# Spatial-gate bias in `branches`: from an accumulating TensorE matmul to a GpSimd product and a VectorE add

A Trainium2 kernel in raw Bass, reviewed for correctness before it was run.

## The reference

~~~python
import jax, jax.numpy as jnp
from jax import lax
import numpy as np
D_MODEL = 2048
BATCH = 1
SEQ = 128
DEPTH = 1
DEC_BATCH = 1
DEC_SEQ = 512
PAST_LEN = 128
GRID_W = 64
N_MOD = 6
EPS = 1e-6
DN_HEADS = 8
DN_DK = 128
DN_DV = 128
DN_CHUNK = 64
CONV_K = 3
QK_W = DN_HEADS * DN_DK
V_W = DN_HEADS * DN_DV
GM_GROUPS = 8
GM_CH = 128
GM_WIDTH = GM_GROUPS * GM_CH
GM_CHUNK = 128
N_IN = 2 * QK_W + 2 * V_W + 4 * DN_HEADS + 2 * GM_WIDTH + 2 * D_MODEL
PEER_HEADS = 8
PEER_NKEYS = 128
PEER_EXPERTS = PEER_NKEYS * PEER_NKEYS
PEER_DKEY = 256
PEER_TOPK = 16
PEER_TOKEN_BLOCK = 128
kernel_name = "hybrid_deltanet_gmlp_peer_diffusion_step"
def rmsnorm(x, w):
    xf = x.astype(jnp.float32)
    y = xf * lax.rsqrt(jnp.mean(xf * xf, axis=-1, keepdims=True) + EPS)
    return (y * w.astype(jnp.float32)).astype(x.dtype)
def l2norm(x):
    xf = x.astype(jnp.float32)
    return (xf * lax.rsqrt(jnp.sum(xf * xf, axis=-1, keepdims=True) + EPS)).astype(x.dtype)
def split_last(a, sizes):
    return jnp.split(a, np.cumsum(sizes)[:-1].tolist(), axis=-1)
def grid_pos_embed(T, dtype):
    rows = T // GRID_W
    r, col = jnp.meshgrid(jnp.arange(rows, dtype=jnp.float32), jnp.arange(GRID_W, dtype=jnp.float32), indexing='ij')
    quarter = D_MODEL // 4
    freq = 1.0 / (10000.0 ** (jnp.arange(quarter, dtype=jnp.float32) / quarter))
    def enc(p):
        ang = p.reshape(-1, 1) * freq
        return jnp.concatenate([jnp.sin(ang), jnp.cos(ang)], axis=-1)
    return jnp.concatenate([enc(r), enc(col)], axis=-1).astype(dtype)
def adaln(cond, w_mod, b_mod):
    m = jax.nn.silu(cond) @ w_mod + b_mod
    return m.reshape(cond.shape[0], N_MOD, D_MODEL)
def short_conv(x, w):
    C = x.shape[-1]
    return lax.conv_general_dilated(x, w[:, None, :].astype(x.dtype), window_strides=(1,),
                                    padding=[(CONV_K // 2, CONV_K // 2)],
                                    dimension_numbers=('NWC', 'WIO', 'NWC'), feature_group_count=C)
def gated_delta_chunked(q, k, v, g, beta, s0):
    B, T, H, _ = q.shape
    n = T // DN_CHUNK
    f32 = jnp.float32
    def to_chunks(a):
        a = a.astype(f32).reshape((B, n, DN_CHUNK, H) + a.shape[3:])
        return jnp.moveaxis(a, (1, 3), (0, 2))
    qc = to_chunks(q) * (DN_DK ** -0.5)
    kc = to_chunks(k)
    vc = to_chunks(v)
    bc = to_chunks(beta)
    gc = jnp.cumsum(to_chunks(g), axis=-1)
    idx = jnp.arange(DN_CHUNK)
    causal = idx[:, None] >= idx[None, :]
    strict = idx[:, None] > idx[None, :]
    decay = jnp.exp(jnp.where(causal, gc[..., :, None] - gc[..., None, :], -jnp.inf))
    kb = kc * bc[..., None]
    m = jnp.where(strict, jnp.einsum('nbhid,nbhjd->nbhij', kb, kc) * decay, 0.0)
    tri = m + jnp.eye(DN_CHUNK, dtype=f32)
    rhs = jnp.concatenate([vc * bc[..., None], kb * jnp.exp(gc)[..., None]], axis=-1)
    sol = lax.linalg.triangular_solve(tri, rhs, left_side=True, lower=True, unit_diagonal=True)
    u_c, w_c = sol[..., :DN_DV], sol[..., DN_DV:]
    qk = jnp.einsum('nbhid,nbhjd->nbhij', qc, kc) * decay
    def step(S, xs):
        qi, ki, ui, wi, gi, qki = xs
        v_new = ui - jnp.einsum('bhcd,bhde->bhce', wi, S)
        o = (jnp.einsum('bhcd,bhde->bhce', qi * jnp.exp(gi)[..., None], S)
             + jnp.einsum('bhij,bhje->bhie', qki, v_new))
        glast = gi[..., -1]
        S = (S * jnp.exp(glast)[..., None, None]
             + jnp.einsum('bhcd,bhce->bhde', ki * jnp.exp(glast[..., None] - gi)[..., None], v_new))
        return S, o
    S, o = lax.scan(step, s0.astype(f32), (qc, kc, u_c, w_c, gc, qk))
    o = jnp.moveaxis(o, (0, 2), (1, 3)).reshape(B, T, H, DN_DV)
    return o.astype(v.dtype), S.astype(v.dtype)
def chunk_spatial_gate(u, vg, norm_w, w_s, b_s):
    B, T, _ = u.shape
    n = T // GM_CHUNK
    u = jax.nn.gelu(u)
    vg = rmsnorm(jax.nn.gelu(vg), norm_w).reshape(B, n, GM_CHUNK, GM_GROUPS, GM_CH)
    mixed = jnp.einsum('gts,bnsgc->bntgc', w_s, vg) + b_s.T[None, None, :, :, None]
    return u * mixed.reshape(B, T, GM_WIDTH)
def peer(h, w_query, sub_keys, expert_u, expert_v):
    B, T, D = h.shape
    q = jnp.einsum('btd,dhk->bthk', h, w_query).reshape(B, T, PEER_HEADS, 2, PEER_DKEY // 2)
    s = jnp.einsum('bthpk,hpnk->bthpn', q, sub_keys)
    sv, si = lax.top_k(s, PEER_TOPK)
    cand = (sv[..., 0, :, None] + sv[..., 1, None, :]).reshape(B, T, PEER_HEADS, PEER_TOPK * PEER_TOPK)
    cidx = (si[..., 0, :, None] * PEER_NKEYS + si[..., 1, None, :]).reshape(B, T, PEER_HEADS, PEER_TOPK * PEER_TOPK)
    best, pos = lax.top_k(cand, PEER_TOPK)
    eidx = jnp.take_along_axis(cidx, pos, axis=-1)
    gates = jax.nn.softmax(best.astype(jnp.float32), axis=-1).astype(h.dtype)
    nb = (B * T) // PEER_TOKEN_BLOCK
    hb = h.reshape(nb, PEER_TOKEN_BLOCK, D)
    ib = eidx.reshape(nb, PEER_TOKEN_BLOCK, PEER_HEADS * PEER_TOPK)
    gb = gates.reshape(nb, PEER_TOKEN_BLOCK, PEER_HEADS * PEER_TOPK)
    def block(args):
        hx, ix, gx = args
        act = jax.nn.gelu(jnp.einsum('nd,ned->ne', hx, expert_u[ix]))
        return jnp.einsum('ne,ned->nd', act * gx, expert_v[ix])
    return lax.map(block, (hb, ib, gb)).reshape(B, T, D)
def trunk_layer(x, mod, s0, lp):
    B, T, _ = x.shape
    sh1, sc1, gt1, sh2, sc2, gt2 = [mod[:, i, None, :] for i in range(N_MOD)]
    h = rmsnorm(x, lp['norm_mix']) * (1 + sc1) + sh1
    proj = h @ lp['w_in']
    qkv, z, bf, bb, af, ab, u, vg, ga, gb = split_last(
        proj, [2 * QK_W + V_W, V_W, DN_HEADS, DN_HEADS, DN_HEADS, DN_HEADS, GM_WIDTH, GM_WIDTH, D_MODEL, D_MODEL])
    qkv = jax.nn.silu(short_conv(qkv, lp['conv_w']))
    q, k, v = split_last(qkv, [QK_W, QK_W, V_W])
    q = l2norm(q.reshape(B, T, DN_HEADS, DN_DK))
    k = l2norm(k.reshape(B, T, DN_HEADS, DN_DK))
    v = v.reshape(B, T, DN_HEADS, DN_DV)
    beta = jax.nn.sigmoid(jnp.stack([bf, bb], 0).astype(jnp.float32))
    a = jnp.stack([af, ab], 0).astype(jnp.float32)
    g = (-jnp.exp(lp['dn_a_log'].astype(jnp.float32))[:, None, None, :]
         * jax.nn.softplus(a + lp['dn_dt_bias'].astype(jnp.float32)[:, None, None, :]))
    o_f, s_f = gated_delta_chunked(q, k, v, g[0], beta[0], s0[:, 0])
    flip = lambda t: jnp.flip(t, axis=1)
    o_b, s_b = gated_delta_chunked(flip(q), flip(k), flip(v), flip(g[1]), flip(beta[1]), s0[:, 1])
    o = o_f + flip(o_b)
    o = rmsnorm(o, lp['dn_norm']) * jax.nn.silu(z.reshape(B, T, DN_HEADS, DN_DV))
    p_a = o.reshape(B, T, V_W) @ lp['w_branch_a']
    p_b = chunk_spatial_gate(u, vg, lp['gm_norm'], lp['gm_w_s'], lp['gm_b_s']) @ lp['w_branch_b']
    merged = jax.nn.sigmoid(ga) * p_a + jax.nn.sigmoid(gb) * p_b
    x = x + gt1 * (merged @ lp['w_out'])
    h2 = rmsnorm(x, lp['norm_ffn']) * (1 + sc2) + sh2
    x = x + gt2 * peer(h2, lp['peer_w_query'], lp['peer_sub_keys'], lp['peer_u'], lp['peer_v'])
    return x, jnp.stack([s_f, s_b], axis=1)
def setup_inputs(seed: int = 0) -> dict:
    key = jax.random.key(seed)
    ks = jax.random.split(key, 32)
    f32 = jnp.float32
    L, D = DEPTH, D_MODEL
    nrm = lambda k, shape, scale: jax.random.normal(k, shape, f32) * scale
    dt = jnp.exp(jax.random.uniform(ks[11], (L, 2, DN_HEADS), f32, np.log(1e-3), np.log(1e-1)))
    return {
        'x_prompt': nrm(ks[0], (BATCH, SEQ, D), 1.0),
        'x_sample': nrm(ks[1], (DEC_BATCH, DEC_SEQ, D), 1.0),
        'state_delta': nrm(ks[2], (DEC_BATCH, DEPTH, 2, DN_HEADS, DN_DK, DN_DV), DN_DK ** -0.5),
        'c': nrm(ks[3], (DEC_BATCH, D), 1.0),
        'c_ctx': nrm(ks[4], (D,), 1.0),
        'w_mod': nrm(ks[5], (L, D, N_MOD * D), D ** -0.5),
        'b_mod': nrm(ks[6], (L, N_MOD * D), 0.02),
        'norm_mix': 1.0 + nrm(ks[7], (L, D), 0.02),
        'w_in': nrm(ks[8], (L, D, N_IN), D ** -0.5),
        'conv_w': nrm(ks[9], (L, CONV_K, 2 * QK_W + V_W), CONV_K ** -0.5),
        'dn_a_log': jnp.log(jax.random.uniform(ks[10], (L, 2, DN_HEADS), f32, 1.0, 16.0)),
        'dn_dt_bias': dt + jnp.log(-jnp.expm1(-dt)),
        'dn_norm': 1.0 + nrm(ks[12], (L, DN_DV), 0.02),
        'gm_norm': 1.0 + nrm(ks[13], (L, GM_WIDTH), 0.02),
        'gm_w_s': nrm(ks[14], (L, GM_GROUPS, GM_CHUNK, GM_CHUNK), GM_CHUNK ** -0.5),
        'gm_b_s': 1.0 + nrm(ks[15], (L, GM_GROUPS, GM_CHUNK), 0.02),
        'w_branch_a': nrm(ks[16], (L, V_W, D), V_W ** -0.5),
        'w_branch_b': nrm(ks[17], (L, GM_WIDTH, D), GM_WIDTH ** -0.5),
        'w_out': nrm(ks[18], (L, D, D), D ** -0.5),
        'norm_ffn': 1.0 + nrm(ks[19], (L, D), 0.02),
        'peer_w_query': nrm(ks[20], (L, D, PEER_HEADS, PEER_DKEY), D ** -0.5),
        'peer_sub_keys': nrm(ks[21], (L, PEER_HEADS, 2, PEER_NKEYS, PEER_DKEY // 2), (PEER_DKEY // 2) ** -0.5),
        'peer_u': nrm(ks[22], (L, PEER_EXPERTS, D), D ** -0.5),
        'peer_v': nrm(ks[23], (L, PEER_EXPERTS, D), PEER_HEADS ** -0.5),
        'norm_final': 1.0 + nrm(ks[24], (D,), 0.02),
    }
def reference(x_prompt, x_sample, state_delta, c, c_ctx, w_mod, b_mod, norm_mix, w_in, conv_w,
              dn_a_log, dn_dt_bias, dn_norm, gm_norm, gm_w_s, gm_b_s, w_branch_a, w_branch_b, w_out,
              norm_ffn, peer_w_query, peer_sub_keys, peer_u, peer_v, norm_final):
    xp = x_prompt
    xs = x_sample + grid_pos_embed(x_sample.shape[1], x_sample.dtype)[None]
    ctx_s0 = jnp.zeros((x_prompt.shape[0], 2, DN_HEADS, DN_DK, DN_DV), x_prompt.dtype)
    new_states = []
    for l in range(DEPTH):
        lp = {
            'norm_mix': norm_mix[l], 'w_in': w_in[l], 'conv_w': conv_w[l], 'dn_a_log': dn_a_log[l],
            'dn_dt_bias': dn_dt_bias[l], 'dn_norm': dn_norm[l], 'gm_norm': gm_norm[l], 'gm_w_s': gm_w_s[l],
            'gm_b_s': gm_b_s[l], 'w_branch_a': w_branch_a[l], 'w_branch_b': w_branch_b[l], 'w_out': w_out[l],
            'norm_ffn': norm_ffn[l], 'peer_w_query': peer_w_query[l], 'peer_sub_keys': peer_sub_keys[l],
            'peer_u': peer_u[l], 'peer_v': peer_v[l],
        }
        mod_ctx = adaln(c_ctx[None, :], w_mod[l], b_mod[l])
        mod_lat = adaln(c, w_mod[l], b_mod[l])
        xp, st = trunk_layer(xp, mod_ctx, ctx_s0, lp)
        new_states.append(st)
        xs, _ = trunk_layer(xs, mod_lat, state_delta[:, l], lp)
    y_prompt = rmsnorm(xp, norm_final)
    y_sample = rmsnorm(xs, norm_final)
    new_state_delta = jnp.stack(new_states, axis=1)
    return (y_prompt, y_sample, new_state_delta)
_drawn_inputs = setup_inputs
def setup_inputs(seed=0):
    import zlib
    import numpy as np
    out = dict(_drawn_inputs(seed))
    spreads = {}
    factors = {'dn_norm': 22.505,
     'gm_norm': 20.016,
     'gm_b_s': 22.832,
     'norm_ffn': 10.89,
     'norm_final': 8.146}
    for name, (base, spread) in spreads.items():
        noise = np.random.default_rng([zlib.crc32(name.encode()), seed]).standard_normal(out[name].shape)
        drawn = base * np.exp(spread * noise) if base else spread * noise
        out[name] = __import__('jax').numpy.asarray(drawn.astype(out[name].dtype))
    for name, factor in factors.items():
        out[name] = (out[name] * factor).astype(out[name].dtype)
    return out
~~~

## The kernel before

This version passed the check below.

Parts that the change does not touch are left out, as marked.

~~~python
import math
from contextlib import ExitStack
import numpy as np
import concourse.bass as bass
from concourse import mybir
from concourse.alu_op_type import AluOpType as ALU
ACT = mybir.ActivationFunctionType
AX_X = mybir.AxisListType.X
F32 = mybir.dt.float32
I32 = mybir.dt.int32
U32 = mybir.dt.uint32
P = 128
D = 2048
KD = D // P
NB = 5
NT = NB * P
LAT = NT - P
H = 8
HD = H * P
NMOD = 6
TOPK = 16
NKEYS = 128
EPS = 1e-6
COL = 512
TILE = 2048
LEVELS = 7
BIG = 1e30
LOWEST = -3.0e38
FULL = 4
FEW = 4
PAIRS = FULL * 16 + (16 - FULL) * FEW
SH1, SC1, GT1, SH2, SC2, GT2 = range(NMOD)
M_FIRST = 2 * D // COL
M_REST = 4 * D // COL
M_VECTOR = range(6, 12)
PICKS = P
DENSE = 224
SPARE = 2 * P - DENSE
PARTS = P // SPARE
HALF = 64
TOKENS = 8
GROUPS = DENSE // TOKENS
PASSES = (((0, 8), (8, 8)), ((0, 8), (8, 4), (12, 4)))
ROWS = 3 * 2 * PICKS + 2 * PICKS // PARTS
# ... lines 45 to 60 left out
def wide(ap, n):
    return ap.unsqueeze(2).to_broadcast([P, ap.shape[1], n])
def over(ap, n):
    return ap.unsqueeze(1).to_broadcast([P, n, ap.shape[1]])
RING, E, HL, C, DD, BG, ARENA = 0, 8192, 12288, 20480, 32768, 41216, 50176
def allocate(nc, ctx):
    def sb(name, shape, dtype=F32):
        return ctx.enter_context(nc.sbuf_tensor(f"{name}_sb", [P, *shape], dtype))
# ... lines 69 to 87 left out
    t.ps = ctx.enter_context(nc.psum_tensor("ps", [P, 8, COL], F32))
    t.mod_rows = nc.dram_tensor("mod_rows", (2, 4 * D), F32).ap()
    t.h_rows = nc.dram_tensor("h_rows", (P, 3 * D), F32).ap()
    t.x_rows = nc.dram_tensor("x_rows", (NB, P, D), F32).ap()
# ... lines 92 to 97 left out
    def sem(name):
        t.own.append(nc.alloc_semaphore(name, t.cleared.pop(0) if t.cleared else None))
# ... lines 100 to 234 left out
def mod_sum(pe, t, n):
    if n in M_VECTOR:
        pe.wait_ge(t.mod_used, 4 * n + 4)
        after(pe, t.mod_row, n)
        pe.matmul(t.ps[0:2, 7, :], t.of_cond[0], t.mod_acc[n % 2][0], start=True, stop=False)
        pe.matmul(t.ps[0:2, 7, :], t.of_cond[1], t.mod_acc[n % 2][1], start=False, stop=True).then_inc(t.mod_summed, 1)
        return
    pe.wait_ge(t.mod_copied, copies(n + 1))
    after(pe, t.mod_row, n)
    pe.matmul(t.ps[0:2, 7, :], t.sel[:, 0:2], t.mod_part, start=True, stop=True).then_inc(t.mod_summed, 1)
def mod_copy(act, nc, t, n):
    act.wait_ge(t.mod_used, 4 * n + 4)
# ... lines 247 to 256 left out
def mod_store(pool, t, n):
    pool.wait_ge(t.mod_row, n + 1)
    pool.dma_start(t.mod_rows[:, n * COL:(n + 1) * COL], t.mod_line).then_inc(t.mod_out[n % 2], 16)
def mod_feed(pool, t, a, m, store=True):
    if m + 3 < 4 * M_REST:
        mod_load(pool, t, a, m + 3)
    n = m // 4
    if m % 4 == 2:
        after(pool, t.mod_row, n - 1)
        pool.dma_start(t.mod_bias[n % 2], a["b_mod"][:, (n + M_FIRST) * COL:(n + M_FIRST + 1) * COL]
                       .partition_broadcast(2)).then_inc(t.mod_bias_in[n % 2], 16)
    if m % 4 == 3 and n and store:
        mod_store(pool, t, n - 1)
# ... lines 270 to 291 left out
def gather_row(pool, nc, t, a, e, slot, full):
    seg, p, adds = of_row(t, e)
    nc.gpsimd.indirect_dma_start(slot, None, a["peer_v" if adds else "peer_u"],
                                 bass.IndirectOffsetOnAxis(ap=seg.index[:, p:p + 1], axis=0)).then_inc(full, 16)
def gather_rows(pool, nc, t, a, behind, n):
    gather_until(pool, nc, t, a, min(behind[n].stop + t.slots, t.rows))
def gather_until(pool, nc, t, a, stop):
# ... lines 299 to 342 left out
def modulation(nc, t, a, block):
# ... lines 344 to 371 left out
    def _(act):
# ... lines 373 to 383 left out
        act.dma_start(t.cw[:], a["conv_w"]).then_inc(t.x_in, 16)
        act.dma_start(t.gate_const[:, 0:16], a["a_log"].partition_broadcast(P)).then_inc(t.x_in, 16)
        act.dma_start(t.gate_const[:, 16:32], a["dt_bias"].partition_broadcast(P)).then_inc(t.x_in, 16)
        act.dma_start(t.stat[:, 32:48], a["norm_mix"]).then_inc(t.x_in, 16)
        act.dma_start(bias, a["b_mod_t"]).then_inc(t.x_in, 16)
        def copy(n):
            tile_done(act, t, 4 * n + 3)
# ... lines 391 to 412 left out
    def _(pe):
# ... lines 414 to 420 left out
        def encode(i):
# ... lines 422 to 425 left out
            pe.matmul(t.ps[:, 3, :], which, row_enc[:, i // 2, i % 2 * COL:(i % 2 + 1) * COL],
                      start=True, stop=True).then_inc(row_ps, 1)
        pe.wait_ge(small_done, 2)
        pe.wait_ge(sel_step, 3)
# ... lines 430 to 441 left out
    def _(dve):
# ... lines 443 to 445 left out
        nc.vector.memset(t.small[:, 38:39], 1.0)
        nc.vector.memset(t.ones[:], 1.0).then_inc(t.init, 1)
        nc.vector.memset(t.eps, EPS).then_inc(t.init, 1)
        nc.vector.memset(t.q_log, -0.5 * math.log(P)).then_inc(t.init, 1)
# ... lines 450 to 471 left out
        for i, out in ((0, t.shift1), (1, t.scale1)):
            nc.vector.tensor_tensor(out[:], t.ps[:, 2, 2 * KD * i:2 * KD * (i + 1)].rearrange("p (k c) -> p k c", c=2),
                                    wide(bias[:, KD * i:KD * (i + 1)], 2), ALU.add).then_inc(biased, 1)
        dve.wait_ge(biased, 2)
        nc.vector.scalar_tensor_tensor(out=t.scale1[:], in0=t.scale1[:], scalar=1.0, in1=wide(t.stat[:, 32:48], 2),
                                       op0=ALU.add, op1=ALU.mult).then_inc(t.init, 1)
    t.tiles += tiles
def mixer_input(nc, t, a, block):
# ... lines 480 to 492 left out
    def _(act):
        act.wait_ge(t.init, 5)
        for k in range(KD):
            act.wait_ge(turned, k + 1)
            nc.scalar.activation(c.h[:, k, :], t.ps[:, first[k % 4] + 1, 0:P], ACT.Identity,
                                 bias=t.shift1[:, k, 0:1], scale=t.scale1[:, k, 0:1]).then_inc(ctx_read, 1)
    @block.tensor
    def _(pe):
# ... lines 501 to 510 left out
def first_batch(nc, t, g):
# ... lines 512 to 554 left out
    def on_vector(dve, n):
# ... lines 556 to 567 left out
        if n == 21:
# ... lines 569 to 576 left out
            dve.wait_ge(made, 1)
            nc.vector.tensor_tensor(m_, m_, over(t.ident[:], H), ALU.add).then_inc(s["m_done"], 1)
            dve.wait_ge(s["m_done"], 1)
            nc.vector.tensor_tensor(x_, m_, over(nmask[:, 0, 0], H), ALU.mult)
        if n == 22:
# ... lines 582 to 584 left out
            dve.wait_ge(s["mt_copied"], 2)
            nc.vector.tensor_tensor(xt, mt, over(nmask[:, 1, 0], H), ALU.mult).then_inc(s["x_done"], 1)
    def on_scalar(act, n, used):
        if n == 19:
# ... lines 589 to 604 left out
def qkv(nc, t, a, g, block):
# ... lines 606 to 640 left out
    def _(pool):
        for n in range(tiles):
            if ctx:
                mod_feed(pool, t, a, n)
            else:
                if 1 <= n <= normed:
                    pool.wait_ge(norm_step, 2 * n)
                    nc.gpsimd.tensor_tensor(heads[:, n - 1, :], s[(n - 1) % 2], norm, ALU.mult).then_inc(qk_done, 1)
                if n == 0:
                    pool.wait_ge(t.index_done, 2)
# ... lines 651 to 657 left out
    def _(pe):
        def norm_sum(n):
# ... lines 660 to 662 left out
            after(pe, norm_step, 2 * (n - 2) + 1)
            pe.matmul(t.ps[:, 4 + n % 2, 0:nt], t.ones[:], sq, start=True, stop=True).then_inc(norm_ps, 1)
        def gate_sums():
            pe.wait_ge(consts_in, 16)
# ... lines 667 to 770 left out
    def _(act):
        def root(n):
            act.wait_ge(norm_ps, n + 1)
            after(act, qk_done, n)
            if ctx:
                nc.scalar.activation(norm, t.ps[:, 4 + n % 2, 0:nt], ACT.Sqrt, bias=t.eps).then_inc(norm_step, 1)
            else:
                nc.scalar.activation(norm, t.ps[:, 4 + n % 2, 0:nt], ACT.Ln, bias=t.eps).then_inc(norm_step, 1)
                act.wait_ge(norm_step, 2 * n + 1)
                nc.scalar.activation(norm, norm, ACT.Exp, scale=-0.5,
                                     bias=t.q_log if n < H else 0.0).then_inc(norm_step, 1)
        for n in range(tiles):
            if ctx and n % 4 == 0 and n:
# ... lines 784 to 804 left out
            if n == q + 2:
# ... lines 806 to 810 left out
                act.wait_ge(gates, 4)
                nc.scalar.activation(log_decay, log_decay, ACT.Ln, bias=1.0).then_inc(gates, 1)
        if ctx:
            mod_copy(act, nc, t, tiles // 4 - 1)
# ... lines 815 to 818 left out
def deltanet(nc, t, a, g, block):
# ... lines 820 to 860 left out
    def _(sp):
        if not ctx:
            sp.dma_start(t.h_rows, h_part).then_inc(h_out, 16)
        if ctx:
            sp.wait_ge(s["batch_done"], 1)
            sp.dma_start(a["new_state"][0].rearrange("h d e -> d h e"), st).then_inc(s["state_out"], 16)
        for r in range(2):
            if not ctx:
                if r:
                    sp.wait_ge(s["batch_done"], nb * r)
                else:
                    sp.wait_ge(t.rows_used, behind[0].start)
# ... lines 873 to 884 left out
        if ctx:
            sp.wait_ge(s["batch_done"], 2)
            sp.dma_start(a["new_state"][1].rearrange("h d e -> d h e"), st).then_inc(s["state_out"], 16)
            sp.wait_ge(s["state_out"], 32)
    @block.gpsimd
    def _(pool):
# ... lines 891 to 901 left out
        def scale_state(n, r, j, b):
            last = P - 1 if r == 0 else 0
            after(pool, s["batch_done"], n)
            if ctx:
                after(pool, s["state_out"], 16 * r)
                nc.gpsimd.memset(st, 0.0).then_inc(s["zeroed"], 1)
                pool.wait_ge(s["zeroed"], n + 1)
            elif j == 0:
# ... lines 910 to 913 left out
        def scale_queries(n, r, j, b):
            pool.wait_ge(s["state_scaled"], n + 1)
            nc.gpsimd.tensor_tensor(qd[n % 2], qd[n % 2], tokens(heads[:, 0:8], b), ALU.mult).then_inc(s["qd_done"], 1)
        def stage(n, r, j, b):
            after(pool, s["decay_ps"], n)
            gl = t.g[:, g.first + b, 8 * r:8 * r + 8]
            nc.gpsimd.tensor_copy(gb, gl.unsqueeze(2).to_broadcast([P, H, P])).then_inc(s["staged"], 1)
        pool.wait_ge(t.masks_in, 16)
        if head:
# ... lines 923 to 946 left out
    def _(pe):
# ... lines 948 to 976 left out
        def decays(n, r, j, b):
            after(pe, s["staged"], n)
            after(pe, s["vtok_read"], n)
            products(0, gb, lambda h: t.tri[:, r, :]).then_inc(s["decay_ps"], 1)
# ... lines 981 to 1010 left out
        def levels(n, r, j, b):
# ... lines 1012 to 1018 left out
            for k in range(1, LEVELS):
# ... lines 1020 to 1025 left out
                if k == 1:
                    after(pe, s["batch_done"], n)
                    pe.wait_ge(s["mt_copied"], 2 * n + 2)
                    turned(6, tokens(heads[:, 8:16], b)).then_inc(s["ktok_ps"], 1)
# ... lines 1030 to 1034 left out
        def finish(n, r, j, b):
# ... lines 1036 to 1044 left out
            for u in range(2):
                pe.wait_ge(s["w_copied"], 2 * n + u + 1)
                for h in range(4 * u, 4 * u + 4):
                    pe.matmul(bank(2 + u)[:, h % 4], xt[n % 2][:, h], vn[:, h], start=True, stop=False)
                    mm = pe.matmul(bank(2 + u)[:, h % 4], wt[:, h], st[:, h], start=False, stop=True)
                mm.then_inc(s["vn_ps"], 1)
            if n + 1 < 2 * nb:
                turn_m(n + 1, *order[n + 1])
            pe.wait_ge(s["qd_done"], n + 1)
            for u in range(2):
                pe.wait_ge(s["vn_copied"], 2 * n + u + 1)
                for h in range(4 * u, 4 * u + 4):
                    pe.matmul(bank(4 + u)[:, h % 4], qd[n % 2][:, h], st[:, h], start=True, stop=False)
                    mm = pe.matmul(bank(4 + u)[:, h % 4], qk[n % 2][:, h], vn[:, h], start=False, stop=True)
                mm.then_inc(s["o_ps"], 1)
                if n + 1 < 2 * nb:
# ... lines 1061 to 1077 left out
    def _(dve):
# ... lines 1079 to 1093 left out
        def strict(n, u, r, j, b):
# ... lines 1095 to 1101 left out
            if u:
                step.sync()
                nc.vector.tensor_tensor(m_, m_, over(t.ident[:], H), ALU.add).then_inc(s["m_done"], 1)
        def first_factor(n, r, j, b):
            dve.wait_ge(s["m_done"], n + 1)
            nc.vector.tensor_tensor(x_[n % 2], m_, over(nmask[:, r, 0], H), ALU.mult)
            dve.wait_ge(s["exp_done"], 5 * n + 5)
            dve.wait_ge(s["kq_ps"], n + 1)
            nc.vector.tensor_tensor(qk[n % 2], banks(0), qk[n % 2], ALU.mult).then_inc(s["tok_done"], 1)
        def second_factor(n, r, j, b):
            dve.wait_ge(s["mt_copied"], 2 * n + 2)
            nc.vector.tensor_tensor(xt[n % 2], mt, over(nmask[:, 1 - r, 0], H), ALU.mult).then_inc(s["x_done"], 1)
        def level(n, r, k):
            if k < LEVELS - 1:
# ... lines 1116 to 1132 left out
        for n, at in enumerate(order):
# ... lines 1134 to 1137 left out
            for k in range(1, LEVELS):
                level(n, r, k)
                if k == 1:
                    dve.wait_ge(s["vtok_ps"], n + 1)
                    nc.vector.tensor_tensor(vn, banks(0), wide(gate(t.beta, r, b, 0, 8), P),
                                            ALU.mult).then_inc(s["vtok_read"], 1)
                elif k == 2:
                    dve.wait_ge(s["ktok_ps"], n + 1)
                    nc.vector.tensor_tensor(kbe, banks(6), wide(gate(t.beg, r, b, 0, 8), P), ALU.mult)
                elif k == 3:
                    nc.vector.tensor_tensor(kd, banks(6), wide(tail, P), ALU.mult).then_inc(s["ktok_read"], 1)
                    use_rows(dve, nc, t, rows[0:1])
                elif n + 1 < 2 * nb:
                    if k < 6:
                        differences(n + 1, k - 4, *order[n + 1])
# ... lines 1153 to 1167 left out
            dve.wait_ge(s["s_ps"], 2 * n + 2)
            nc.vector.tensor_tensor(st, st2, banks(6), ALU.add).then_inc(s["batch_done"], 1)
    @block.scalar
    def _(act):
# ... lines 1172 to 1174 left out
        def exponents(n, u):
            for i, (ap, scale) in enumerate(((m_, -1.0), (qk[n % 2], 1.0))):
                act.wait_ge(s["diff_done"], 5 * n + 2 * u + i + 1)
                nc.scalar.activation(half(ap, u), half(ap, u), ACT.Exp, scale=scale).then_inc(s["exp_done"], 1)
            if u:
                act.wait_ge(s["diff_done"], 5 * n + 5)
                nc.scalar.activation(tail, tail, ACT.Exp).then_inc(s["exp_done"], 1)
        def transposed(n):
            act.wait_ge(s["mt_ps"], n + 1)
            after(act, s["level_masked"], 6 * n)
            for u in range(2):
                nc.scalar.activation(half(mt, u), bank(6 + u), ACT.Copy).then_inc(s["mt_copied"], 1)
        if ctx:
            root(0)
            for u in range(2):
                exponents(0, u)
            transposed(0)
        for n in range(2 * nb):
            for k in range(1, LEVELS):
                for u in range(2):
                    act.wait_ge(s["p_ps"], 12 * n + 2 * (k - 1) + u + 1)
                    nc.scalar.activation(half(pm, u), bank(4 + u), ACT.Copy).then_inc(s["p_copied"], 1)
                if n + 1 < 2 * nb:
                    if k == 4:
                        root(n + 1)
                    if k >= 5:
                        exponents(n + 1, k - 5)
            for u in range(2):
                act.wait_ge(s["w_ps"], 2 * n + u + 1)
                nc.scalar.activation(half(wt, u), bank(4 + u), ACT.Copy, scale=-1.0).then_inc(s["w_copied"], 1)
            for u in range(2):
                act.wait_ge(s["vn_ps"], 2 * n + u + 1)
                nc.scalar.activation(half(vn, u), bank(2 + u), ACT.Copy).then_inc(s["vn_copied"], 1)
            if n + 1 < 2 * nb:
                transposed(n + 1)
def branches(nc, t, a, g, block):
    nt, nb, ctx, h, o = g.nt, g.nb, g.ctx, g.h, g.o_all
    on, gm = g.on, g.gm
    vg = g.vg.rearrange("p (b n) -> p b n", b=nb)
    act_out = [g.d(4096 + i * nt, nt) for i in range(2)]
    staged = [g.d(4096 + (2 + i) * nt, nt).rearrange("p (b n) -> p b n", b=nb) for i in range(2)]
    sq, gm_norm = t.m[:, E:E + HD], t.m[:, E + HD:E + 2 * HD]
    ws = t.m[:, E + 2 * HD:E + 3 * HD].rearrange("p (g n) -> p g n", g=H)
    bs_rows = t.m[:, E + 3 * HD:E + 4 * HD]
    bs = bs_rows.rearrange("p (g n) -> p g n", g=H)
    bs_zero = t.sem("br_bs_zero")
    so = t.stat[:, 0:nb * H].rearrange("p (b h) -> p b h", b=nb)
    sv = t.stat[:, 40:40 + nb]
    (gm_in, o_step, o_root, oT_ps, oT_read, z_read, o_staged, vg_bank, vg_done, vg_step, mix_ps, mix_read, u_read) = (
        t.sem("br_" + n) for n in ("gm_in", "o_step", "o_root", "oT_ps", "oT_read", "z_read", "o_staged", "vg_bank",
                                   "vg_done", "vg_step", "mix_ps", "mix_read", "u_read"))
    t.u_read, t.mix_read = u_read, mix_read
    m0 = 3 * H
    behind = take(t, [0] * (2 * H + 1) if ctx else [5, 4] * (H // 2) + [34] + [5] * (H - 2) + [4, 0], 4)
    z_behind, vg_behind, u_behind = behind[0:H], behind[H], behind[H + 1:]
    @block.sync
    def _(sp):
        for n in range(4, H):
            load_tile(sp, t, a["w_z"], n, n)
        sp.dma_start(gm_norm, a["gm_norm"].partition_broadcast(P)).then_inc(gm_in, 16)
        sp.dma_start(ws.rearrange("p g n -> p (g n)"), a["gm_w_s"]).then_inc(gm_in, 16)
        for n in range(8):
            load_tile(sp, t, a["w_vg"], H + n, n)
            if n == 3:
                sp.wait_ge(bs_zero, 1)
                sp.dma_start(bs_rows[0:1, :], a["gm_b_s"]).then_inc(gm_in, 16)
        for n in range(H):
            load_tile(sp, t, a["w_u"], H + 8 + n, n)
        for n in range(4):
            load_tile(sp, t, a["w_ga_r"], 2 * H + 8 + n, n)
    @block.gpsimd
    def _(pool):
        pool.wait_ge(t.batch_done, 2 * nb)
        nc.gpsimd.memset(bs_rows, 0.0).then_inc(bs_zero, 1)
        if not ctx:
            gather_rows(pool, nc, t, a, [range(t.held, t.held)], 0)
        pool.wait_ge(o_step, 2 * nb + 2)
        for n in range(H):
            after(pool, oT_ps, n - 1)
            nc.gpsimd.tensor_tensor(staged[n % 2], o[:, :, n, :], so[:, :, n:n + 1].to_broadcast([P, nb, P]),
                                    ALU.mult).then_inc(o_staged, 1)
            if ctx:
                if n in (5, 7):
                    mod_feed(pool, t, a, m0 + n // 2 - 2)
            elif n:
                gather_rows(pool, nc, t, a, behind, n - 1)
        if ctx:
            for m in range(m0 + 2, m0 + 12):
                mod_feed(pool, t, a, m)
        else:
            gather_rows(pool, nc, t, a, behind, 2 * H)
            gather_ahead(pool, nc, t, a)
    @block.tensor
    def _(pe):
        def turn(n):
            after(pe, oT_read, n - 1)
            pe.wait_ge(o_staged, n + 1)
            for b in range(nb):
                mm = pe.transpose(t.ps[:, 4 + n % 2, b * P:(b + 1) * P], staged[n % 2][:, b], t.ident[:])
            mm.then_inc(oT_ps, 1)
        def mix(n):
            pe.wait_ge(vg_step, 2 * nb + 2)
            after(pe, mix_read, n - 1)
            for b in range(nb):
                out = t.ps[:, 4 + n % 2, b * P:(b + 1) * P]
                pe.matmul(out, vg[:, b, n * P:(n + 1) * P], ws[:, n, :], start=True, stop=False)
                mm = pe.matmul(out, t.ones[:], bs[:, n, :], start=False, stop=True)
            mm.then_inc(mix_ps, 1)
        for n in range(H):
            after(pe, z_read, n - 3)
            if n == 0 and not ctx:
                pe.wait_ge(t.h_in, 16)
            tile_full(pe, t, n)
            project(pe, t.ps[:, n % 4, 0:nt], tile_slot(t, n), h).then_inc(t.tile_done, 1)
            turn(n)
        for c in range(2):
            for kq in range(4):
                tile_full(pe, t, H + 4 * c + kq)
                for b in range(nb):
                    if kq == 0 and c == 0:
                        pe.wait_ge(z_read, H)
                    if kq == 0 and c == 1:
                        pe.wait_ge(oT_read, H)
                    for kk in range(4):
                        k = 4 * kq + kk
                        mm = pe.matmul(t.ps[:, 4 * c + b, :], h[:, k, b * P:(b + 1) * P],
                                       tile_slot(t, H + 4 * c + kq)[:, kk * COL:(kk + 1) * COL],
                                       start=(k == 0), stop=(k == KD - 1))
                    if kq == 3 and b < nb - 1:
                        mm.then_inc(vg_bank, 1)
                mm.then_inc(t.tile_done, 1)
        for n in range(H):
            if n < 4:
                pe.wait_ge(vg_done, nb)
            after(pe, u_read, n - 3)
            tile_full(pe, t, H + 8 + n)
            project(pe, t.ps[:, n % 4, 0:nt], tile_slot(t, H + 8 + n), h).then_inc(t.tile_done, 1)
            if n:
                mix(n - 1)
            if ctx and n in (0, 2):
                mod_sum(pe, t, m0 // 4 + n // 2)
        mix(H - 1)
    @block.vector
    def _(dve):
        dve.wait_ge(t.batch_done, 2 * nb)
        for b in range(nb):
            if b:
                dve.wait_ge(o_step, 2 * b)
            flat = o[:, b].rearrange("p h n -> p (h n)")
            nc.vector.tensor_tensor(sq, flat, flat, ALU.mult).then_inc(o_step, 1)
            dve.wait_ge(o_step, 2 * b + 1)
            nc.vector.tensor_reduce(so[:, b, :], sq.rearrange("p (h n) -> p h n", h=H), AX_X,
                                    ALU.add).then_inc(o_step, 1)
        dve.wait_ge(o_step, 2 * nb)
        nc.vector.tensor_scalar(so, so, 1.0 / P, EPS, ALU.mult, ALU.add).then_inc(o_step, 1)
        dve.wait_ge(o_root, 1)
        nc.vector.reciprocal(so, so).then_inc(o_step, 1)
        for n in range(H):
            dve.wait_ge(z_read, n + 1)
            dve.wait_ge(oT_ps, n + 1)
            nc.vector.scalar_tensor_tensor(out=on[:, n, :], in0=t.ps[:, 4 + n % 2, 0:nt], scalar=t.dn_norm,
                                           in1=act_out[n % 2], op0=ALU.mult, op1=ALU.mult).then_inc(oT_read, 1)
            if ctx and n % 2:
                mod_products(dve, nc, t, m0 + n // 2)
            use_rows(dve, nc, t, z_behind[n])
        if ctx:
            for m in range(m0 + 4, m0 + 8):
                mod_products(dve, nc, t, m)
        use_rows(dve, nc, t, vg_behind)
        dve.wait_ge(vg_done, 2 * nb)
        dve.wait_ge(oT_read, H)
        for b in range(nb):
            if b:
                dve.wait_ge(vg_step, b)
            nc.vector.tensor_tensor_reduce(sq, vg[:, b, :], vg[:, b, :], 1.0, 0.0, ALU.mult, ALU.add,
                                           sv[:, b:b + 1]).then_inc(vg_step, 1)
        dve.wait_ge(vg_step, nb)
        nc.vector.tensor_scalar(sv, sv, 1.0 / HD, EPS, ALU.mult, ALU.add).then_inc(vg_step, 1)
        dve.wait_ge(o_root, 2)
        nc.vector.reciprocal(sv, sv).then_inc(vg_step, 1)
        dve.wait_ge(vg_step, nb + 2)
        dve.wait_ge(gm_in, 48)
        for b in range(nb):
            nc.vector.scalar_tensor_tensor(out=vg[:, b, :], in0=vg[:, b, :], scalar=sv[:, b:b + 1], in1=gm_norm,
                                           op0=ALU.mult, op1=ALU.mult).then_inc(vg_step, 1)
        for n in range(H):
            dve.wait_ge(u_read, n + 1)
            dve.wait_ge(mix_ps, n + 1)
            nc.vector.tensor_tensor(gm[:, n, :], t.ps[:, 4 + n % 2, 0:nt], act_out[n % 2],
                                    ALU.mult).then_inc(mix_read, 1)
            if ctx and n in (0, 2):
                mod_finish(dve, nc, t, m0 // 4 + n // 2)
            if ctx and n % 2:
                mod_products(dve, nc, t, m0 + 8 + n // 2)
            use_rows(dve, nc, t, u_behind[n])
    @block.scalar
    def _(act):
        act.wait_ge(o_step, 2 * nb + 1)
        nc.scalar.activation(so, so, ACT.Sqrt).then_inc(o_root, 1)
        for n in range(H):
            tile_done(act, t, n)
            after(act, oT_read, n - 1)
            nc.scalar.activation(act_out[n % 2], t.ps[:, n % 4, 0:nt], ACT.Silu).then_inc(z_read, 1)
            gelu_rows(act, nc, t, z_behind[n])
        gelu_rows(act, nc, t, vg_behind)
        for c in range(2):
            for b in range(nb):
                if b < nb - 1:
                    act.wait_ge(vg_bank, (nb - 1) * c + b + 1)
                else:
                    tile_done(act, t, H + 4 * c + 3)
                nc.scalar.activation(vg[:, b, c * COL:(c + 1) * COL], t.ps[:, 4 * c + b, :],
                                     ACT.Gelu_apprx_tanh).then_inc(vg_done, 1)
        act.wait_ge(vg_step, nb + 1)
        nc.scalar.activation(sv, sv, ACT.Sqrt).then_inc(o_root, 1)
        act.wait_ge(oT_read, H)
        for n in range(H):
            tile_done(act, t, H + 8 + n)
            after(act, mix_read, n - 1)
            nc.scalar.activation(act_out[n % 2], t.ps[:, n % 4, 0:nt], ACT.Gelu_apprx_tanh).then_inc(u_read, 1)
            gelu_rows(act, nc, t, u_behind[n])
    t.tiles += 2 * H + 8
def merge(nc, t, a, g, block):
    nt, nb, ctx, h, merged = g.nt, g.nb, g.ctx, g.h, g.merged
    on, gm = g.on, g.gm
    sig = [t.m[:, E + i * nt:E + (i + 1) * nt] for i in range(2)]
    other = t.m[:, E + 2 * nt:E + 3 * nt]
    sets = 1 if ctx else 2
    behind = take(t, [0] * KD if ctx else [2] * 5 + [1] * 9 + [0, 0] if nb == 1 else [10] * (KD - 3) + [8, 0, 0], 5)
    m0 = 5 * H
    loaded = 16 if nb == 3 or ctx else 32
    joined = nb == 1 and not ctx
    gate_done, part_done, part_step, ahead = (t.sem("mg%d_%s" % (nb, n)) for n in ("gate_done", "part_done", "part_step", "ahead"))
    t.part_step, t.ahead, t.loaded = part_step, ahead, loaded
    @block.sync
    def _(sp):
# ... lines 1411 to 1413 left out
        for n in range(4):
            load_tile(sp, t, a["w_out"], 4 * KD + n, n)
    @block.gpsimd
    def _(pool):
        if ctx:
            for m in range(m0, m0 + 8):
                mod_feed(pool, t, a, m)
            mod_store(pool, t, m0 // 4 + 1)
        else:
            if nb == 3:
                pool.wait_ge(t.index_done, 2)
            else:
                pool.wait_ge(t.mix_read, H)
            gather_rows(pool, nc, t, a, behind, KD - 1)
            gather_ahead(pool, nc, t, a)
    @block.tensor
    def _(pe):
        if joined:
            pe.wait_ge(t.u_read, H)
        for n in range(KD):
            for s, (x, chunks) in enumerate(((h, KD), (on, H), (h, KD), (gm, H))):
                after(pe, part_done if s % 2 else gate_done, 2 * (n - sets) + s // 2 + 1)
                if joined and n == 0 and s == 3:
                    pe.wait_ge(t.mix_read, H)
                if nb == 3 and n == 1 and s == 0:
                    pe.wait_ge(t.score_read, 2 * H)
# ... lines 1440 to 1450 left out
    def _(act):
        if nb == 3:
            act.wait_ge(t.index_done, 2)
        if joined:
            act.wait_ge(t.mix_read, H)
        if nb == 1:
            act.dma_start(g.x[:, 0], a["x"][0] if ctx else t.x_rows[g.first]).then_inc(ahead, 16)
        if not ctx:
            act.dma_start(g.gt1, row(t, GT1, g.cond)).then_inc(ahead, 16)
        for n in range(KD):
# ... lines 1461 to 1472 left out
    def _(dve):
        if joined:
            dve.wait_ge(t.mix_read, H)
        for n in range(KD):
            for u, dst in ((0, merged[:, n]), (1, other)):
# ... lines 1478 to 1492 left out
def merge_one(nc, t, a, g, block):
# ... lines 1494 to 1504 left out
    def _(sp):
# ... lines 1506 to 1512 left out
        for n in range(4):
            load_tile(sp, t, a["w_out"], 48 + n, n)
    @block.gpsimd
    def _(pool):
        if ctx:
            for m in range(m0, m0 + 12):
                mod_feed(pool, t, a, m)
            mod_store(pool, t, m0 // 4 + 2)
        else:
            pool.wait_ge(t.mix_read, H)
            gather_rows(pool, nc, t, a, behind, 15)
            gather_ahead(pool, nc, t, a)
    @block.tensor
    def _(pe):
        def turn(c):
# ... lines 1528 to 1531 left out
            mm.then_inc(turned, 1)
        pe.wait_ge(t.u_read, H)
        n = 0
        for c in range(4):
            for s, (x, tiles) in enumerate(((h, 4), (g.on, 2), (h, 4), (g.gm, 2))):
                after(pe, part_done if s % 2 else gate_done, 2 * (c - 1) + s // 2 + 1)
                if c == 0 and s == 3:
                    pe.wait_ge(t.mix_read, H)
                for kq in range(tiles):
                    tile_full(pe, t, n)
# ... lines 1542 to 1553 left out
    def _(act):
        def keep(c):
            act.wait_ge(turned, c + 1)
            nc.scalar.activation(merged[:, 4 * c:4 * c + 4, :],
                                 t.ps[:, 4 + c % 2, :].rearrange("p (k n) -> p k n", k=4),
                                 ACT.Copy).then_inc(merged_done, 1)
        act.wait_ge(t.mix_read, H)
        act.dma_start(g.x[:, 0], a["x"][0] if ctx else t.x_rows[g.first]).then_inc(ahead, 16)
        if not ctx:
            act.dma_start(g.gt1, row(t, GT1, g.cond)).then_inc(ahead, 16)
        for c in range(4):
            for u in range(2):
                tile_done(act, t, 12 * c + 6 * u + 3)
                after(act, part_done, 2 * (c - 1) + u + 1)
                nc.scalar.activation(sig[u], t.ps[:, 2 * u, :], ACT.Sigmoid).then_inc(gate_done, 1)
                if c and not u:
                    keep(c - 1)
            for rows in behind[4 * c:4 * c + 4]:
# ... lines 1572 to 1575 left out
    def _(dve):
        dve.wait_ge(t.mix_read, H)
        for c in range(4):
            for u, dst in ((0, row_part), (1, other)):
# ... lines 1580 to 1585 left out
                nc.vector.tensor_tensor(dst, t.ps[:, 2 * u + 1, :], sig[u], ALU.mult).then_inc(part_done, 1)
                if ctx and not u and c < 3:
                    for m in range(m0 + 4 * c, m0 + 4 * c + 2):
                        mod_products(dve, nc, t, m)
                if not u:
                    use_rows(dve, nc, t, behind[4 * c])
                    use_rows(dve, nc, t, behind[4 * c + 1])
# ... lines 1593 to 1602 left out
def output_projection(nc, t, a, g, block):
# ... lines 1604 to 1661 left out
    def _(act):
# ... lines 1663 to 1670 left out
        if last:
            for b in range(nb):
                act.dma_start(x[:, b], t.x_rows[g.first + b]).then_inc(x2_in, 16)
        act.dma_start(g.norm2, a["norm_ffn"].partition_broadcast(P)).then_inc(norm_in, 16)
        act.dma_start(g.scale2, row(t, SC2, g.cond)).then_inc(norm_in, 16)
        act.dma_start(g.shift2, row(t, SH2, g.cond)).then_inc(norm_in, 16)
        if last:
            act.dma_start(x_c, t.x_rows[0]).then_inc(fin_in, 16)
            act.dma_start(gt_c, row(t, GT2, 0)).then_inc(fin_in, 16)
            act.dma_start(norm_c, a["norm_final"].partition_broadcast(P)).then_inc(fin_in, 16)
        gelu_rows(act, nc, t, behind[0])
        for c in range(4):
# ... lines 1683 to 1771 left out
    def _(pool):
# ... lines 1773 to 1777 left out
        for c in range(4):
            for b in range(nb):
                pool.wait_ge(part_done, nb * c + b + 1)
                if c < 3:
                    cols = x[:, b, c * COL:(c + 1) * COL]
                    nc.gpsimd.tensor_tensor(cols, cols, part[:, b], ALU.add).then_inc(part_added, 1)
                if last:
                    gather_rows(pool, nc, t, a, behind, nb * c + b + 1)
# ... lines 1786 to 1818 left out
def scores(nc, t, a, g, block):
# ... lines 1820 to 1869 left out
    def _(pool):
        def distances(pool, h):
            pool.wait_ge(spot_done, h + 1)
            nc.gpsimd.tensor_tensor(spot_at, spot_f, apart.to_broadcast([P, 2 * n5]), ALU.mult).then_inc(spread_step, 1)
            for u in range(2):
                nc.gpsimd.tensor_tensor(
# ... lines 1876 to 1892 left out
        else:
            if spread:
                pool.wait_ge(t.h2_copied, 4 * nb)
                nc.gpsimd.memset(apart, 256.0).then_inc(spread_step, 1)
                pool.wait_ge(spread_step, 1)
                nc.gpsimd.tensor_tensor(steps, t.iota, apart.to_broadcast([P, TOPK]), ALU.mult).then_inc(spread_step, 1)
                pool.wait_ge(spread_step, 2)
            for h in range(spread):
# ... lines 1901 to 2079 left out
def experts(nc, t, a, block):
# ... lines 2081 to 2176 left out
    def _(pe):
# ... lines 2178 to 2200 left out
        def spare_sum():
            pe.wait_ge(kept_done, 16)
            pe.wait_ge(t.rows_used, spare.stop)
            for k in range(4):
                pe.matmul(t.ps[0:SPARE, 4 + k, :], t.sel[:, 0:SPARE], spare.total[:, k * COL:(k + 1) * COL],
                          start=True, stop=True).then_inc(spare_ps, 1)
        def turn(q):
            pe.wait_ge(folded, max(8, 4 * q + 4))
# ... lines 2209 to 2274 left out
    def _(act):
# ... lines 2276 to 2354 left out
        for h in range(2):
# ... lines 2356 to 2366 left out
            if h:
                act.wait_ge(gate_ps, 2 * GROUPS)
                act.wait_ge(t.x_spilled, 16 * (2 * NB - 1))
                act.dma_start(gt, row(t, GT2, 1)).then_inc(consts_in, 16)
                act.dma_start(norm, a["norm_final"].partition_broadcast(P)).then_inc(consts_in, 16)
                load_x(0)
            for s in range(HALF):
# ... lines 2374 to 2535 left out
def build(nc, a):
    with ExitStack() as ctx:
# ... lines 2538 to 2540 left out
        def retire():
# ... lines 2542 to 2545 left out
            for sem in t.own:
                nc.gpsimd.sem_clear(sem)
                nc.release_semaphore(sem)
# ... lines 2549 to 2592 left out
def constants():
# ... lines 2594 to 2608 left out
    small = np.concatenate([np.tile(np.arange(16), (P, 1)), np.tile(np.repeat([P ** -0.5, 1.0], H), (P, 1))], 1)
# ... lines 2610 to 2617 left out
    return {"c_iota": np.tile(np.arange(P, dtype=np.float32), (P, 1)), "c_ident": ident, "c_tri": tri.reshape(P, 2 * P), "c_masks": masks,
# ... lines 2619 to 2654 left out
OUTS = {"y": (NT, D), "new_state": (2, H, P, P)}
def kernel(**inputs):
# ... lines 2657 to 2660 left out
    a = {k: nc.dram_tensor(k, v.shape, F32, kind="ExternalInput").ap() for k, v in arrays.items()}
    a |= {k: nc.dram_tensor(k, v, F32, kind="ExternalOutput").ap() for k, v in OUTS.items()}
# ... lines 2663 to 2667 left out
~~~

## The change

The spatial gate needs `u * (W·vg + b)`. The earlier form added `b` in PSUM with a second matmul of `t.ones` against a zeroed tile whose first row held the bias. This version broadcasts the bias to all partitions by DMA, lets GpSimd form `u * b` in the idle `staged` buffers, and has VectorE add that to `u * (W·vg)`. TensorE loses half of its `mix` matmuls, and GpSimd's row gathers and modulation feeds are interleaved with the new products.

~~~diff
--- before.py
+++ after.py
@@ -1216,9 +1216,9 @@
     sq, gm_norm = t.m[:, E:E + HD], t.m[:, E + HD:E + 2 * HD]
     ws = t.m[:, E + 2 * HD:E + 3 * HD].rearrange("p (g n) -> p g n", g=H)
     bs_rows = t.m[:, E + 3 * HD:E + 4 * HD]
     bs = bs_rows.rearrange("p (g n) -> p g n", g=H)
-    bs_zero = t.sem("br_bs_zero")
+    biased, gm_step = t.sem("br_biased"), t.sem("br_gm_step")
     so = t.stat[:, 0:nb * H].rearrange("p (b h) -> p b h", b=nb)
     sv = t.stat[:, 40:40 + nb]
     (gm_in, o_step, o_root, oT_ps, oT_read, z_read, o_staged, vg_bank, vg_done, vg_step, mix_ps, mix_read, u_read) = (
         t.sem("br_" + n) for n in ("gm_in", "o_step", "o_root", "oT_ps", "oT_read", "z_read", "o_staged", "vg_bank",
@@ -1235,18 +1235,21 @@
         sp.dma_start(ws.rearrange("p g n -> p (g n)"), a["gm_w_s"]).then_inc(gm_in, 16)
         for n in range(8):
             load_tile(sp, t, a["w_vg"], H + n, n)
             if n == 3:
-                sp.wait_ge(bs_zero, 1)
-                sp.dma_start(bs_rows[0:1, :], a["gm_b_s"]).then_inc(gm_in, 16)
+                sp.wait_ge(t.batch_done, 2 * nb)
+                sp.dma_start(bs_rows, a["gm_b_s"].partition_broadcast(P)).then_inc(gm_in, 16)
         for n in range(H):
             load_tile(sp, t, a["w_u"], H + 8 + n, n)
         for n in range(4):
             load_tile(sp, t, a["w_ga_r"], 2 * H + 8 + n, n)
     @block.gpsimd
     def _(pool):
+        def bias(n):
+            pool.wait_ge(u_read, n + 1)
+            nc.gpsimd.tensor_tensor(staged[n % 2], act_out[n % 2].rearrange("p (b n) -> p b n", b=nb),
+                                    over(bs[:, n, :], nb), ALU.mult).then_inc(biased, 1)
         pool.wait_ge(t.batch_done, 2 * nb)
-        nc.gpsimd.memset(bs_rows, 0.0).then_inc(bs_zero, 1)
         if not ctx:
             gather_rows(pool, nc, t, a, [range(t.held, t.held)], 0)
         pool.wait_ge(o_step, 2 * nb + 2)
         for n in range(H):
@@ -1258,12 +1261,24 @@
                     mod_feed(pool, t, a, m0 + n // 2 - 2)
             elif n:
                 gather_rows(pool, nc, t, a, behind, n - 1)
         if ctx:
-            for m in range(m0 + 2, m0 + 12):
+            for m in range(m0 + 2, m0 + 7):
                 mod_feed(pool, t, a, m)
         else:
-            gather_rows(pool, nc, t, a, behind, 2 * H)
+            gather_rows(pool, nc, t, a, behind, H)
+        pool.wait_ge(gm_in, 48)
+        pool.wait_ge(oT_ps, H)
+        for n in range(H):
+            after(pool, mix_read, n - 1)
+            bias(n)
+            if not ctx:
+                gather_rows(pool, nc, t, a, behind, H + 1 + n)
+            elif n % 2 == 0:
+                mod_feed(pool, t, a, m0 + 7 + n // 2)
+        if ctx:
+            mod_feed(pool, t, a, m0 + 11)
+        else:
             gather_ahead(pool, nc, t, a)
     @block.tensor
     def _(pe):
         def turn(n):
@@ -1275,11 +1290,10 @@
         def mix(n):
             pe.wait_ge(vg_step, 2 * nb + 2)
             after(pe, mix_read, n - 1)
             for b in range(nb):
-                out = t.ps[:, 4 + n % 2, b * P:(b + 1) * P]
-                pe.matmul(out, vg[:, b, n * P:(n + 1) * P], ws[:, n, :], start=True, stop=False)
-                mm = pe.matmul(out, t.ones[:], bs[:, n, :], start=False, stop=True)
+                mm = pe.matmul(t.ps[:, 4 + n % 2, b * P:(b + 1) * P], vg[:, b, n * P:(n + 1) * P], ws[:, n, :],
+                               start=True, stop=True)
             mm.then_inc(mix_ps, 1)
         for n in range(H):
             after(pe, z_read, n - 3)
             if n == 0 and not ctx:
@@ -1360,9 +1374,13 @@
         for n in range(H):
             dve.wait_ge(u_read, n + 1)
             dve.wait_ge(mix_ps, n + 1)
             nc.vector.tensor_tensor(gm[:, n, :], t.ps[:, 4 + n % 2, 0:nt], act_out[n % 2],
-                                    ALU.mult).then_inc(mix_read, 1)
+                                    ALU.mult).then_inc(gm_step, 1)
+            dve.wait_ge(gm_step, n + 1)
+            dve.wait_ge(biased, n + 1)
+            out = gm[:, n, :].rearrange("p (b n) -> p b n", b=nb)
+            nc.vector.tensor_tensor(out, out, staged[n % 2], ALU.add).then_inc(mix_read, 1)
             if ctx and n in (0, 2):
                 mod_finish(dve, nc, t, m0 // 4 + n // 2)
             if ctx and n % 2:
                 mod_products(dve, nc, t, m0 + 8 + n // 2)
~~~

## The check

The check is the build for the chip, then a run in the instruction-level simulator with its race detector on. The run must end, and the outputs must be finite and agree with the reference within bounds. The ways it can end:

A. it passes
B. a data race: two accesses to the same memory (SBUF, PSUM or DRAM) that nothing orders, a PSUM bank conflict among them
C. a semaphore race: a wait that different increments can meet, or an increment or clear that is not ordered with a wait and can change what the wait sees
D. deadlock or hang: instructions wait on each other for ever, whether the build finds the cycle, the simulator stops, or the run times out
E. NaN or inf turns up in an output or on the way
F. wrong values: finite, but they differ from the reference by more than the check allows
G. a read of memory that was never written or still holds another tile's data, or an access out of bounds
H. the build refuses the kernel: no space, an operand or instruction that the hardware rules do not allow, or a check of the builder such as low-precision accumulation
I. the chip stops the program with an error

## The review, before the run

**`staged` reuse, highest risk.** In the z phase GpSimd writes `staged` and TensorE transposes it. The new writer first waits `pool.wait_ge(oT_ps, H)`, so all eight transposes have finished.
- In the u phase, write n follows `after(pool, mix_read, n - 1)`. That count means the add of trip n-2, the last reader of this half, is done.
- The add itself waits `biased` at n+1.
- The residual doubt is whether hidden allocation lets something else use `g.d(4096 + 2*nt ...)` after the z phase. Nothing shown does. `act_out` sits directly below it and was already live through the u phase.

**`act_out`.** It now has two readers. ScalarE rewrites half n%2 after `mix_read` reaches n-1. That increment now sits on the add, which waited for `biased`, so both the VectorE and the GpSimd reads are covered.

**`gm`.** The product increments `gm_step`. VectorE waits `gm_step` n+1 before the in-place add. `mix_read` moved to the add, so consumers waiting `t.mix_read` at H see finished values. The same wait covers later reuse of the E region and of `staged`.

**`bs_rows`.** It spans E+3072 to E+4096, ending exactly at HL, and is disjoint from `sq`, `gm_norm` and `ws`.
- The DMA waits `batch_done` at 2·nb, the condition the old memset used. It also follows the load of tile H+3, hence z tile 7.
- Three DMAs give `gm_in` 48. GpSimd waits 48 before reading, which is the full count.
- `partition_broadcast` on a sliced two-dimensional DRAM row already works for `b_mod`. The old destination `[1, 1024]` suggests the same form for `gm_b_s`.

**PSUM.** Each 128-column block is now one matmul with start and stop. The bank sequence 4 + n%2 and the `after(pe, mix_read, n - 1)` guard are unchanged. The Trainium skill's PSUM page says a starting matmul clears status bits over the bank but leaves data alone, so neighbouring finished blocks survive.

**Deadlock, latent group.** Before the bias loop GpSimd calls `gather_rows(..., H)`, which by its `stop + t.slots` bound needs only rows through `vg_behind` to be used. VectorE does that before it touches vg.
- In trip n, bias(n) precedes `gather_rows(..., H + 1 + n)`. VectorE uses `u_behind[n]` only after the add of trip n.
- A five-row trip with four slots needs its fifth row during the trip. GpSimd is then already in that gather call.
- ScalarE's `u_read` n+2 follows `gelu_rows(u_behind[n])`, whose fifth row comes from that same call. No cycle.

**Deadlock, ctx group, m0 = 24.** Feeds run m0+2..m0+6, then m0+7..m0+10 on n = 0, 2, 4, 6, then m0+11. With the two z-phase feeds that is all twelve, once each.
- Feed 31 stores row 6 and waits `mod_row` 7, which comes from `mod_finish(6)` after add 0. Bias(0) was issued before that feed, and `mod_sum(6)` comes before `mix(0)` on TensorE.
- Feed 35 waits `mod_row` 8, from `mod_finish(7)` at n=2.
- Products m0+8, 9, 10, 11 at n = 1, 3, 5, 7 need loads from feeds m0+5, 6, 7, 8. All are issued in time.
- If the load ring has three slots, feed m waits for product m. Feeds m0+8, 9, 10 on trips 2, 4, 6 follow products on trips 1, 3, 5.

**Layout and numerics.** PSUM holds channels on partitions and tokens on the free axis. `over(bs[:, n, :], nb)` repeats b[g, t] over blocks, as the ones matmul did. Distributing u over the sum changes only fp32 rounding.

**Hardware rules.** GpSimd touches only SBUF. The VectorE add has two SBUF inputs, both full-height views from partition 0. One extra semaphore per call is the only new resource, and the total is hidden.

**Least trusted place:** the longer life of `staged`, because the allocation of neighbouring regions is not visible.

A 87, B 4, C 1, D 3, E 0.5, F 1.5, G 1, H 2, I 0.

Forecast: A.

## The result

The version passed the check. It also gave the right result on a Trainium2 chip.

## An earlier try

An earlier version of this change deadlocked:

~~~text
DeadlockException: Deadlock detected!
simulate(): machine quiescent with 11 timeline(s) still parked — deadlock:
  core 0 I-3109: parked on SemWait { wait: SyncWait { sync_type: semaphore, id: 104, ant_name: Some("tile_done"), wait_mode: sem_ge_imm, wait_value: Some(80), wait_reg: None }, receive_overhead_ns: 0 }
  core 0 I-3164: parked on SemWait { wait: SyncWait { sync_type: semaphore, id: 119, ant_name: Some("mod_used"), wait_mode: sem_ge_imm, wait_value: Some(34), wait_reg: None }, receive_overhead_ns: 8 }
  core 0 I-3543: parked on DeviceAcquire { device: Engine { engine: PE, component: WAIT_STAGE }, role: OTHER, parts: DeviceParts { mask: 65535, mode: 0 } }
  core 0 I-3543: parked on SemWait { wait: SyncWait { sync_type: semaphore, id: 217, ant_name: Some("br_mix_read"), wait_mode: sem_ge_imm, wait_value: Some(4), wait_reg: None }, receive_overhead_ns: 29 }
  core 0 I-3545: parked on DeviceAcquire { device: Engine { engine: PE, component: WAIT_STAGE }, role: OTHER, parts: DeviceParts { mask: 65535, mode: 0 } }
[cut]
~~~

From that version to this one:

~~~diff
--- before.py
+++ after.py
@@ -1267,21 +1267,23 @@
         else:
             gather_rows(pool, nc, t, a, behind, H)
         pool.wait_ge(gm_in, 48)
         pool.wait_ge(oT_ps, H)
         for n in range(H):
             after(pool, mix_read, n - 1)
             bias(n)
             if not ctx:
                 gather_rows(pool, nc, t, a, behind, H + 1 + n)
-            elif n < 5:
-                mod_feed(pool, t, a, m0 + 7 + n)
-        if not ctx:
+            elif n % 2 == 0:
+                mod_feed(pool, t, a, m0 + 7 + n // 2)
+        if ctx:
+            mod_feed(pool, t, a, m0 + 11)
+        else:
             gather_ahead(pool, nc, t, a)
     @block.tensor
     def _(pe):
         def turn(n):
             after(pe, oT_read, n - 1)
             pe.wait_ge(o_staged, n + 1)
             for b in range(nb):
                 mm = pe.transpose(t.ps[:, 4 + n % 2, b * P:(b + 1) * P], staged[n % 2][:, b], t.ident[:])
             mm.then_inc(oT_ps, 1)
~~~

## Which parts matter

Each of these was run through the same check:

- the change without its part at lines 1279 to 1281 (from `out = t.ps[:, 4 + n % 2, b * P:(b + 1) * P]`) of the kernel before: gave wrong values ("output 0 (1, 128, 2048): relative error 9.240e-01 (under 2e-2 is asked for); farthest at (0, 125, 80): 17.22063446044922 for -59.78432083129883 / output 1 (1, 512, 2048): relative error 9.085e-01 (under 2e-2 is asked for); farthest at (0, 198, 738): 58.339019775390625 for -40.37887191772461 / output 2 (1, 1, 2, 8, 128, 128): relative error 5.268e-06 (under 2e-2 is asked for); farthest at (0, 0, 1, 1, 76, 46): 1.6100353002548218 for 1.6100480556488037")
- the change without its part at lines 1364 to 1364 (from `ALU.mult).then_inc(mix_read, 1)`) of the kernel before: failed with a data race ("RaceCondition: Single-core race (core 0) / WRITE(arena_sb) without proper synchronization with prior op READ(arena_sb) which is Pool instruction #79, but this WRITE is only synchronized with Pool instructions through #69. / Prior Instruction I-3151 :  PL TensorTensor wait:S[br_u_read]>=1 out=[dt.float32@arena_sb_set+37120:[[50176, 128], [1, 128]]] in=[dt.float32@arena_sb_set+36864:[[50176, 128], [1, 128]], dt.float32@arena_sb_set+11264:[[50176, 128], [1, 128]]] op=AluOpType.mult  update:S[br_biased]++1")

## Why

**Order of feeds and bias products.** The earlier try decides this place. There the ctx group issued `mod_feed(pool, t, a, m0 + 7 + n)` on trips 0 to 4. With m0 = 24, trip 2 fed tile 33 and so loaded tile 36.

The dump shows a wait for `mod_used` 34. That is not a multiple of four, so it is neither the `mod_sum` nor the `mod_copy` wait, both of which use `4 * n + 4`. It fits a three-deep load ring in which tile 36 takes tile 33's slot and needs products 0 to 33 done. The body of `mod_load` is left out and the dump does not name that waiter's engine, so this is a reading of the numbers.

TensorE is parked on `br_mix_read` 4. By `after(pe, mix_read, n - 1)` that is `mix(5)`. So `mix(4)` had passed its wait for 3, and the adds of trips 0 to 2 were done. GpSimd had therefore finished `bias(2)`.

In code order on GpSimd, the feed of trip 2 stands before `bias(3)`. In code order on VectorE, trip 3 waits `biased` 4 and adds, and only then reaches `mod_products(dve, nc, t, m0 + 8 + n // 2)`, which is product 33. GpSimd's feed waits for product 33, product 33 stands behind an add that waits for `bias(3)`, and `bias(3)` stands behind the feed. That closes the cycle.

In this version the feeds of the loop stand on even trips, and under the same reading of the ring:
- Tile 31 on trip 0 needs product 31, which VectorE does before the vg work.
- Tiles 32, 33 and 34 on trips 2, 4 and 6 need the products of trips 1, 3 and 5, whose bias products GpSimd has already issued.
- Tile 35 comes after the loop and needs the product of trip 7.

**`act_out` with two readers.** ScalarE rewrites a half after `after(act, mix_read, n - 1)`. That count now comes from the add, which first passed `dve.wait_ge(biased, n + 1)`, so it covers GpSimd's read as well as VectorE's.

The run without the change at the `mix_read` line shows what happens otherwise. That run also lacks the add and its wait on `biased`, which belong to the same part. `mix_read` then comes from the multiply alone, and a write races with a GpSimd read. The reported read has inputs at 36864, which is DD + 4096 (`act_out[0]`), and 11264, which is E + 3072 (`bs`), and it waits `br_u_read` >= 1. That is `bias(0)` with 128 tokens. The report does not name the writer; ScalarE's next use of the half fits.

**`staged`.** The z-phase transposes end before `pool.wait_ge(oT_ps, H)`. In the u phase, `after(pool, mix_read, n - 1)` holds write n until the add of trip n-2 has read that half. Dropping either wait was not run.

**In-place add on `gm`.** The add reads what the multiply wrote on the same engine. `dve.wait_ge(gm_step, n + 1)` orders them, and the waits on `mix_read` shown in `merge` and `merge_one` count a semaphore that, within `branches`, only the add raises.

**The bias counted once.** `bs_rows` now holds the bias on all 128 partitions. The old matmul of `t.ones` would sum it to 128 times the bias, and the add would bring one more. The run that kept the old matmuls gave relative errors of 9.240e-01 and 9.085e-01 in the two y outputs. The state output, which does not pass through the gate, stayed at 5.268e-06.

**The broadcast.** The DMA follows `sp.wait_ge(t.batch_done, 2 * nb)`, the condition the old memset used. GpSimd reads after `gm_in` 48, the full count of three DMAs.

**Not settled.** The bodies of `gather_until`, `gather_ahead` and `take` are left out. The placement of the latent group's gathers rests on the pass and on the code shown, with no run that moves them.

## On a chip

This version gave the right result on a Trainium2 chip, which settles values but says nothing of time. The Trainium skill's page "SBUF — State Buffer" says that a VectorE instruction with two SBUF inputs contends with a GpSimd instruction that reads SBUF, and that the later one to start waits, so the new add and the bias products may delay each other. No timing is shown.

## The review in hindsight

The forecast was right. The step that decided it was the trip-by-trip count of the ctx feeds: "If the load ring has three slots, feed m waits for product m. Feeds m0+8, 9, 10 on trips 2, 4, 6 follow products on trips 1, 3, 5." The earlier try deadlocked at that relation, and its wait for `mod_used` 34 fits the assumed ring depth.

The `act_out` paragraph also named the edge that the race report later pointed to: the increment sits on the add, which waits for `biased`.

Two flaws are real. The place called least trusted was the life of `staged`, while the shown failures fell on the feed order, on the old bias matmul when it was kept and, as the race report is read above, on `act_out`; the feeds, with margins of a single trip, deserved that name. And "four slots" was stated as a fact, although the body of `take` and the setting of `t.slots` are not shown.

## What to carry to other kernels

When work on a critical path moves to an engine that also feeds a ring, write out for each trip what the feed waits for, and check that the producer of that count does not stand behind work the same engine issues later. One trip too early was enough to deadlock here. When a buffer gains a second reader, check that the next writer's wait covers both readers, as it does here because the release comes from an instruction that has waited for both; the run that released after the first alone was reported as a race. When an operand changes from one filled row to a broadcast over all partitions, check every matmul that sums over those partitions: a stationary operand of ones then counts the value once per partition.
